# A change to a kernel

A Trainium2 kernel in raw Bass. Each change is traced through the code before it is run; then its result is given, and at the end why.

## The inputs

From the reference program:

~~~python
D_MODEL = 1024
BATCH = 1
SEQ = 1024
DEPTH = 1
DEC_BATCH = 1
DEC_SEQ = 32
PAST_LEN = 128
CHUNK = 64
Q_BLOCK = 128
T_BLOCK = 256
N_MEM = 256
EPS = 1e-6
NEG_INF = -1e30
MLA_HEADS = 8
MLA_Q_LORA = 384
MLA_KV_LORA = 256
MLA_NOPE = 64
MLA_ROPE = 32
MLA_V = 64
ROPE_THETA = 10000.0
MLA_SCALE = (MLA_NOPE + MLA_ROPE) ** -0.5
DIFF_HEADS = 8
DIFF_DH = 32
DIFF_V = 2 * DIFF_DH
DIFF_SCALE = DIFF_DH ** -0.5
MEM_HEADS = 4
MEM_DH = 128
MEM_SCALE = MEM_DH ** -0.5
PEER_HEADS = 8
PEER_NKEYS = 128
PEER_EXPERTS = PEER_NKEYS * PEER_NKEYS
PEER_DKEY = 256
PEER_HALF = PEER_DKEY // 2
PEER_TOPK = 16
BR_A = MLA_HEADS * MLA_V
BR_B = DIFF_HEADS * DIFF_V
BR_M = MEM_HEADS * MEM_DH
IN_SIZES = (MLA_Q_LORA, MLA_KV_LORA, MLA_ROPE, DIFF_HEADS * 2 * DIFF_DH, DIFF_HEADS * 2 * DIFF_DH, BR_B, BR_M)
IN_WIDTH = MLA_Q_LORA + MLA_KV_LORA + MLA_ROPE + 3 * DIFF_HEADS * 2 * DIFF_DH + BR_M
kernel_name = "streaming_hybrid_mla_diffattn_peer_step"
~~~

The reference program's inputs, by name, type and shape:

~~~text
x_prompt: float32 [1, 1024, 1024]
x_sample: float32 [1, 32, 1024]
cache_mla_ckv: float32 [1, 1, 128, 256]
cache_mla_krope: float32 [1, 1, 128, 32]
cache_diff_k: float32 [1, 1, 128, 8, 64]
cache_diff_v: float32 [1, 1, 128, 8, 64]
cache_mem_k: float32 [1, 1, 256, 4, 128]
cache_mem_v: float32 [1, 1, 256, 4, 128]
mem_prompt: float32 [1, 256, 1024]
norm_mix: float32 [1, 1024]
w_in: float32 [1, 1024, 2720]
mla_q_norm: float32 [1, 384]
w_uq: float32 [1, 384, 768]
mla_kv_norm: float32 [1, 256]
w_uk: float32 [1, 256, 512]
w_uv: float32 [1, 256, 512]
diff_lq1: float32 [1, 32]
diff_lk1: float32 [1, 32]
diff_lq2: float32 [1, 32]
diff_lk2: float32 [1, 32]
diff_subln: float32 [1, 64]
norm_mem: float32 [1, 1024]
w_mem_kv: float32 [1, 1024, 1024]
w_br_a: float32 [1, 512, 1024]
w_br_b: float32 [1, 512, 1024]
w_br_m: float32 [1, 512, 1024]
w_gate: float32 [1, 1024, 3072]
b_gate: float32 [1, 3072]
w_o: float32 [1, 1024, 1024]
norm_ffn: float32 [1, 1024]
peer_wq: float32 [1, 1024, 2048]
peer_subkeys: float32 [1, 8, 2, 128, 128]
peer_u: float32 [1, 16384, 1024]
peer_v: float32 [1, 16384, 1024]
norm_final: float32 [1024]
~~~

## The kernel

This version passes the check below. Parts that the changes do not touch are left out, as marked.

~~~python
import itertools
from contextlib import ExitStack
import numpy as np
import concourse.bass as bass
from concourse import mybir
F32 = mybir.dt.float32
I32 = mybir.dt.int32
U32 = mybir.dt.uint32
ALU = mybir.AluOpType
ACT = mybir.ActivationFunctionType
AX = mybir.AxisListType.X
P = 128
D = 1024
DC = D // P
SEQ, DEC, PAST = 1024, 32, 128
TOK = SEQ + DEC
TILES = -(-TOK // P)
ROWS = TILES * P
PAD_ROWS = ROWS + 2 * P
CACHE = ROWS
KEYS = ROWS + PAST
MEM = 256
EPS = 1e-6
HEADS = 8
NOPE, ROPE, VD = 64, 32, 64
QK = NOPE + ROPE
# ... lines 27 to 34 left out
TOPK = 16
KEY_TILES = SEQ // P
SAMPLE = KEY_TILES
SAMPLE_KEYS = PAST + DEC
# ... lines 39 to 41 left out
BRANCHES = 3
# ... lines 43 to 46 left out
Z_DK, Z_DV, Z_MQ = Z_DQ + BR, Z_DQ + 2 * BR, Z_DQ + 3 * BR
HALF_BR = BR // 2
# ... lines 49 to 63 stand in the diff
def sums(counts):
    return [sum(counts[:i]) for i in range(len(counts))]
def reach(eng, sem, value, base=0):
    if value > 0:
        eng.wait_ge(sem, base + value)
class InputsOrder:
    def __init__(self, sp):
        nt = sp.nt
        wide = [("dq", b) for b in range(4)] + [("mq", b) for b in range(4)]
        for name in ("dk", "dv"):
            for half in range(2):
                for i in range(nt):
                    wide.append((name, 2 * i + half))
        narrow = [(name, i) for i in range(nt) for name in ("lat", "ups", "heads")]
        self.units = []
        for k in range(max(len(wide), len(narrow))):
            self.units += wide[k:k + 1] + narrow[k:k + 1]
        at = self.units.index(("dk", 2 * nt - 1)) + 1
        self.units[at:at] = [("dkturn", i) for i in range(nt)]
        mm = [(name, i) for i in range(nt) for name in ("cq", "kv")]
        turn = [("h", 2 * i + j) for i in range(nt) for j in range(2)]
        for name, i in self.units:
            if name == "ups":
                mm += [(part, i) for part in ("q0", "q1", "k", "v")]
            elif name in ("dq", "mq", "dk", "dv"):
                mm.append((name, i))
            elif name == "lat":
                turn += [("cqT", i), ("kvT", i)]
            elif name == "heads":
                turn += [("kT", 2 * i), ("kT", 2 * i + 1), ("qT", 2 * i), ("qT", 2 * i + 1)]
            else:
                turn.append(("dkT", i))
        self.mm = {key: n for n, key in enumerate(mm)}
        self.turn = {key: n for n, key in enumerate(turn)}
        self.on_dve = [key[0] in ("cq", "kv") for key in mm]
        self.taken = [sum(d == self.on_dve[n] for d in self.on_dve[:n + 1]) for n in range(len(mm))]
        self.by_act = len(mm) - sum(self.on_dve)
        self.by_dve = sum(self.on_dve)
        self.turns, self.mms = len(turn), len(mm)
        self.chunk_end = []
        for c in range(len(A_CHUNKS)):
            if c < 2:
                key = (("cq", "kv")[c], nt - 1)
            else:
                name, half = ("dq", "mq", "dk", "dv")[(c - 2) // 2], (c - 2) % 2
                key = (name, 2 * half + 1) if name in ("dq", "mq") else (name, 2 * (nt - 1) + half)
            self.chunk_end.append(self.mm[key])
class AttendOrder:
    BLOCKS = 4
    def __init__(self, sp):
        self.nt, self.jobs, self.slots = sp.nt, [], []
        for g in range(PAIRS):
            for kind, heads in (("mla", 2), ("diff", 2), ("mem", 1)):
                for u in range(heads):
                    for t in sp.tiles:
                        keys = MEM if kind == "mem" else (t + 1) * P if t < KEY_TILES else SAMPLE_KEYS
                        self.jobs.append((g, kind, u, t, keys, len(self.slots)))
                        self.slots += [kind] * (2 if kind == "diff" else 1)
        self.n = len(self.jobs) // PAIRS
        self.last = {k: max(i for i, j in enumerate(self.jobs[:self.n]) if j[1] == k) for k in ("mla", "diff", "mem")}
        self.o_groups = -(-sp.nt // self.BLOCKS)
        self.turn, self.o_turn, self.turns = {}, {}, 0
        for j in range(len(self.jobs) + 2):
            if j < len(self.jobs):
                self.turn[j] = self.turns
                self.turns += self.groups(j)
            if j % self.n == 1 and j > self.n:
                self.o_turn[j // self.n - 1] = self.turns
                self.turns += 3 * self.o_groups
        self.mixed = list(itertools.accumulate(int(j[1] == "diff") for j in self.jobs))
        self.shifted = list(itertools.accumulate(int(k == "diff") for k in self.slots))
        self.k_in = 48 if sp.sample else 16
        self.mems = 1 + sp.sample
# ... lines 137 to 140 left out
A_OF = [InputsOrder(sp) for sp in SPANS]
C_OF = [AttendOrder(sp) for sp in SPANS]
UNITS = 2 * BRANCHES
# ... lines 144 to 149 stand in the diff
U_SLOTS = GROUPS_ALL * TOPK
BLOCK = 2 * TOPK
V_LAG = 48
STEPS = U_SLOTS + V_LAG + 4
# ... lines 154 to 163 stand in the diff
        self.memory()
        self.semaphores()
        self.counts()
    def memory(self):
        nc = self.nc
        def sb(ctx, name, shape, dt=F32):
            return ctx.enter_context(nc.sbuf_tensor(name, shape, dt))
# ... lines 171 to 181 left out
        self.A, self.C, self.D, self.E, self.F = [], [], [], [], []
# ... lines 183 to 190 left out
        for sp in SPANS:
# ... lines 192 to 194 left out
            with ExitStack() as outer:
                first = sb(outer, f"DF_w{sp.i}", [P, DC, 2 * P]), sb(outer, f"DF_w_br{sp.i}", [P, 4, 2 * P])
# ... lines 197 to 210 left out
        self.ps_s = [psum(f"scores{i}", D) for i in range(2)]
        self.ps_t, self.ps_o, self.ps_y = psum("turn", 512), psum("o", 512), psum("y_sum", D)
        self.ps_m = [self.ps_s[i // 2][:, 512 * (i % 2):512 * (i % 2 + 1)] for i in range(4)]
        self.ps_2 = [self.ps_t[:, :], self.ps_o[:, :]]
    def inputs_memory(self, ctx, sp, sb):
        m, i, nt = {}, sp.i, sp.nt
        m["hT"] = sb(ctx, f"A_hT{i}", [P, DC, sp.width])
# ... lines 218 to 220 left out
        m["kv"] = [sb(ctx, f"A_kv{i}_{t}", [P, KV_LORA + ROPE]) for t in range(nt)]
        m["krr"] = sb(ctx, f"A_krr{i}", [P, nt, ROPE])
        m["cqT"], m["kvT"] = sb(ctx, f"A_cqT{i}", [P, Q_LORA]), sb(ctx, f"A_kvT{i}", [P, KV_LORA])
        m["ms"], m["root"], m["rs"] = (sb(ctx, f"A_{n}{i}", [P, 3 * nt]) for n in ("ms", "root", "rs"))
# ... lines 225 to 230 stand in the diff
            m["xt"] = [sb(inner, f"A_xt{i}_{k}", [P, D]) for k in range(2)]
            m["xn"] = [sb(inner, f"A_xn{i}_{k}", [P, D]) for k in range(2)]
        m["flat"] = [sb(ctx, f"A_flat{i}_{k}", [P, 512]) for k in range(2)]
        m["q_sb"], m["k_sb"] = sb(ctx, f"A_q_sb{i}", [P, HEADS, QK]), sb(ctx, f"A_k_sb{i}", [P, HEADS, QK])
# ... lines 235 to 249 left out
        m, i, nt = {}, sp.i, sp.nt
# ... lines 251 to 265 left out
        m["oT"] = {k: sb(ctx, f"C_oT_{k}{i}", [P, nt, P]) for k in ("mla", "diff", "mem")}
# ... lines 267 to 270 left out
    def merge_memory(self, ctx, sp, sb, first):
        m, i = {}, sp.i
        m["hT"], m["oT"] = sb(ctx, f"D_hT{i}", [P, DC, sp.n]), sb(ctx, f"D_oT{i}", [P, BRANCHES * 4, sp.n])
        m["w_gate"] = [first[0]] + [sb(ctx, f"D_w_gate{i}_{b}", [P, DC, 2 * P]) for b in range(1, BRANCHES)]
        m["w_br"] = [first[1]] + [sb(ctx, f"D_w_br{i}_{b}", [P, 4, 2 * P]) for b in range(1, BRANCHES)]
        m["gate"] = [sb(ctx, f"D_gate{i}_{k}", [P, sp.n]) for k in range(2)]
        m["part"], m["acc"] = sb(ctx, f"D_part{i}", [P, sp.n]), [sb(ctx, f"D_acc{i}_{k}", [P, sp.n]) for k in range(2)]
        return m
    def out_memory(self, ctx, sp, sb):
# ... lines 280 to 286 stand in the diff
    def score_memory(self, ctx, sp, sb, first):
        m, i = {}, sp.i
        m["w_q"] = [first[0], sb(ctx, f"F_w_q{i}_1", [P, DC, QUERY])]
        m["skT"] = [first[1][:, 0:2, 0:P], sb(ctx, f"F_skT{i}_1", [P, 2, P])]
        m["qT"] = [sb(ctx, f"F_qT{i}_{k}", [P, 2, sp.n]) for k in range(2)]
        m["sc"] = [sb(ctx, f"F_sc{i}_{k}", [P, sp.nt, QUERY]) for k in range(2)]
# ... lines 293 to 296 left out
        self.h2 = [keep(f"G_h2_{i}", [P, D]) for i in range(2)]
        self.x1, self.g_fin = keep("G_x1", [P, D]), keep("G_g_fin", [P, D])
        self.zw = [keep(f"G_zw{i}", [P, 4 * QUADS * 32]) for i in range(2)]
        self.sc = [keep(f"G_sc{i}", [P, 2, P]) for i in range(2)]
# ... lines 301 to 328 left out
        self.a_x, self.a_w, self.a_up, self.a_g = two("a_x"), two("a_w"), sem("a_up"), sem("a_g")
# ... lines 330 to 334 left out
        self.a_k_out, self.a_q_out, self.a_dkT_out = sem("a_k_out"), sem("a_q_out"), sem("a_dkT_out")
# ... lines 336 to 345 left out
        self.d_h, self.d_o, self.d_w = sem("d_h"), sem("d_o"), [sem(f"d_w{b}") for b in range(BRANCHES)]
        self.d_projected, self.d_opened, self.d_gated = sem("d_projected"), sem("d_opened"), sem("d_gated")
        self.e_w, self.e_g, self.e_x, self.e_out = [sem(f"e_w{c}") for c in range(DC)], sem("e_g"), two("e_x"), two("e_out")
        self.e_projected, self.e_added, self.e_squares, self.e_roots = (
            sem(n) for n in ("e_projected", "e_added", "e_squares", "e_roots"))
        self.e_normed, self.e_turned, self.e_turn_out = sem("e_normed"), sem("e_turned"), sem("e_turn_out")
        self.f_w, self.f_out = two("f_w"), two("f_out")
# ... lines 353 to 355 left out
        self.sc_in, self.h2_in, self.x1_in, self.y_out = two("g_sc_in"), two("g_h2_in"), sem("g_x1_in"), sem("g_y_out")
# ... lines 357 to 360 left out
        self.dotted, self.group_dotted, self.gelu_done = sem("g_dotted"), sem("g_group_dotted"), sem("g_gelu_done")
        self.w_turned, self.z_made, self.weighed = sem("g_w_turned"), sem("g_z_made"), sem("g_weighed")
        self.y_taken, self.squares, self.roots, self.y_ready = (sem(n) for n in ("g_y_taken", "g_squares", "g_roots", "g_y_ready"))
    def counts(self):
        nts = [sp.nt for sp in SPANS]
        self.nt0 = sums(nts)
# ... lines 367 to 378 left out
        self.e_out0 = [sums([32 * ((n + 1 - i) // 2) for n in nts]) for i in range(2)]
        self.f_sc0 = sums([2 * HEADS * n // 2 for n in nts])
        self.f_out0 = sums([16 * (1 + sp.sample) * HEADS // 2 for sp in SPANS])
    def ticks(self):
        out = []
        for sp in SPANS:
# ... lines 385 to 396 left out
        return out
    def plan(self):
# ... lines 399 to 405 stand in the diff
            turn = min(first, done + int((goal - done) * dense / (dense + scoring))) if sp.i else 0
            sofar, heads = 0.0, 0
            for name, cost in own:
# ... lines 409 to 419 left out
        for _ in dense:
# ... lines 421 to 425 left out
        for _ in steps:
# ... lines 427 to 429 left out
        for sp in SPANS:
# ... lines 431 to 437 left out
    def open_stage(self, sp_eng, i, name):
        at = AT[i, name]
# ... lines 440 to 446 left out
    def pool(self, pool):
# ... lines 448 to 467 left out
        for k in range(U_SLOTS + V_LAG):
            if k < U_SLOTS:
# ... lines 470 to 472 left out
                if k >= SLOTS_G:
                    pool.wait_ge(self.dotted, k - SLOTS_G + 1)
# ... lines 475 to 485 left out
    def gather(self, pool, buf, table, rows, signal):
        pool.indirect_dma_start(out=buf[:, :], out_offset=None, in_=table,
                                in_offset=bass.IndirectOffsetOnAxis(ap=rows, axis=0)).then_inc(signal, 16)
# ... lines 489 to 495 stand in the diff
            eng.wait_ge(self.a_mm, self.a_mm0[sp.i] + A_OF[sp.i].chunk_end[c - 2] + 1)
        w = self.a["w_in"].rearrange("(c p) n -> p c n", p=P)
        eng.dma_start(self.A[sp.i]["w_in"][c % 2][:, :, 0:n], w[:, :, lo:lo + n]).then_inc(self.a_w[c % 2], 16)
    def first_inputs(self, eng, sp):
        self.load_x(eng, sp, 0)
        eng.dma_start(self.A[sp.i]["g_mix"][:, :], self.a["norm_mix"].to_broadcast([P, D])).then_inc(self.a_g, 16)
# ... lines 502 to 505 left out
    def inputs_sp(self, eng, sp):
        m, o, a, s, i, nt = self.A[sp.i], A_OF[sp.i], self.a, self.s, sp.i, sp.nt
# ... lines 508 to 510 left out
        if i == 0:
# ... lines 512 to 517 left out
            eng.dma_start(self.b_gate[:, :, :], a["b_gate"].rearrange("p (b e) -> p b e", e=DC)).then_inc(self.consts_in, 16)
# ... lines 519 to 527 left out
        eng.dma_start(s["hT"].rearrange("c p n -> p c n")[:, :, sp.cols], m["hT"][:, :, :]).then_inc(self.a_h_out, 16)
# ... lines 529 to 532 left out
        def taken(key):
# ... lines 534 to 540 stand in the diff
                eng.dma_start(s["krope"][own, :], m["krr"][:, u, :]).then_inc(self.a_kv_out, 16)
            elif name == "ups":
                taken(("v", u))
                eng.dma_start(s["vm"][own, :], m["v_sb"][:, :]).then_inc(self.a_v_out, 16)
            elif name == "heads":
# ... lines 546 to 552 stand in the diff
                eng.dma_start(s[name + "T"][u, :, sp.cols], m["flat"][k % 2][:, 0:sp.width]).then_inc(self.a_flat_out[k % 2], 16)
                if u % 2:
# ... lines 555 to 561 stand in the diff
                if name == "dk" and t == nt - 1:
                    self.load_w_in(eng, sp, 8 + half)
            else:
                turned(("dkT", u))
                eng.dma_start(s["dkT"].rearrange("c p n -> p c n")[:, :, own], m["dkT"][:, :, :]).then_inc(self.a_dkT_out, 16)
# ... lines 567 to 572 left out
        eng.wait_ge(self.a_q_out, 16 * done)
# ... lines 574 to 577 left out
    def inputs_pe(self, pe, sp):
        m, o, i, nt = self.A[sp.i], A_OF[sp.i], sp.i, sp.nt
# ... lines 580 to 590 left out
        def product(key, lhs, rhs):
# ... lines 592 to 597 left out
            width = rhs[0].shape[-1]
# ... lines 599 to 662 left out
        m, o, i, nt = self.A[sp.i], A_OF[sp.i], sp.i, sp.nt
# ... lines 664 to 679 left out
        def take(key, dst, width, scale=1.0):
# ... lines 681 to 729 left out
        m, o, i, nt = self.A[sp.i], A_OF[sp.i], sp.i, sp.nt
# ... lines 731 to 827 left out
        cache = slice(CACHE, CACHE + PAST)
# ... lines 829 to 899 left out
        def copy(dst, width, top=P):
# ... lines 901 to 948 left out
    def banks(self, sp):
# ... lines 950 to 952 left out
    def attend_sp(self, eng, sp):
        m, o, a, s, i = self.C[sp.i], C_OF[sp.i], self.a, self.s, sp.i
        self.open_stage(eng, i, "attend")
# ... lines 956 to 970 stand in the diff
        for g in range(PAIRS):
            done = self.c_job0[i] + (g - 1) * o.n
            for u in range(2):
                if g:
                    scored(g - 1, u)
                eng.dma_start(m["q_mla"][u][0:QK, :], s["qT"][2 * g + u, :, sp.cols]).then_inc(self.c_mla[u], 16)
# ... lines 977 to 982 left out
            eng.dma_start(m["q_diff"][:, :], s["dqT"][g, :, sp.cols]).then_inc(self.c_diff, 16)
# ... lines 984 to 987 left out
            eng.dma_start(m["q_mem"][:, :], s["mqT"][g, :, sp.cols]).then_inc(self.c_mem, 16)
# ... lines 989 to 997 left out
    def attend_pe(self, pe, sp):
        m, o, i, nt = self.C[sp.i], C_OF[sp.i], sp.i, sp.nt
        ident, jobs = self.ident, o.jobs
        ps_t, ps_o = self.banks(sp)
        banks = len(ps_t)
        self.enter(pe, i, "attend")
        def free_slot(at):
# ... lines 1005 to 1007 left out
            if o.slots[at] == "diff":
                pe.wait_ge(self.c_shifted, 2 * self.c_mix0[i] + o.shifted[at])
            else:
                pe.wait_ge(self.c_exped, self.c_slot0[i] + at + 1)
        def scores(j):
            g, kind, u, t, keys, slot = jobs[j]
            if t == sp.tiles[0]:
                if kind == "mla":
                    pe.wait_ge(self.c_mla[u], self.c_mla0[i] + (g + 1) * (16 + o.k_in))
                elif kind == "diff":
# ... lines 1018 to 1025 stand in the diff
                n = min(512, keys - c)
                for k in range(o.slots_of(j)):
                    if kind == "mla":
# ... lines 1029 to 1039 left out
        def turn(j, n):
            _, kind, _, _, keys, slot = jobs[j]
# ... lines 1042 to 1046 left out
            probs, at, c = m["probs"][slot % 6], o.turn[j] + n, o.BLOCKS * P * n
# ... lines 1048 to 1052 left out
        def weigh(j):
            g, kind, u, t, keys, _ = jobs[j]
# ... lines 1055 to 1058 left out
            blocks = -(-keys // P)
            for b in range(blocks):
                w = min(P, keys - b * P)
# ... lines 1062 to 1068 stand in the diff
            last.then_inc(self.c_weighed, 1)
        def turn_o(g):
            at = o.o_turn[g]
            for kind in ("mla", "diff", "mem"):
                if kind == "diff":
                    pe.wait_ge(self.c_normed, PAIRS * i + g + 1)
                else:
                    pe.wait_ge(self.c_taken, self.c_job0[i] + g * o.n + o.last[kind] + 1)
                for c in range(o.o_groups):
                    bank_free(at)
                    for b in range(o.BLOCKS * c, min(o.BLOCKS * c + o.BLOCKS, nt)):
                        lo = (b - o.BLOCKS * c) * P
# ... lines 1081 to 1100 left out
    def attend_act(self, act, sp):
        m, o, i, s, nt = self.C[sp.i], C_OF[sp.i], sp.i, self.s, sp.nt
        jobs = o.jobs
        ps_t, _ = self.banks(sp)
        banks = len(ps_t)
        self.enter(act, i, "attend")
        def exp(j):
            _, kind, _, _, keys, slot = jobs[j]
            act.wait_ge(self.c_maxed, self.c_job0[i] + j + 1)
            for k in range(o.slots_of(j)):
                col, at = 2 * (j % 4) + k, slot + k
# ... lines 1112 to 1160 left out
    def attend_dve(self, dve, sp):
        m, o, i, nt = self.C[sp.i], C_OF[sp.i], sp.i, sp.nt
        jobs = o.jobs
        _, ps_o = self.banks(sp)
        banks = len(ps_o)
        self.enter(dve, i, "attend")
        def maximum(j):
            _, kind, u, t, keys, slot = jobs[j]
            col = 2 * (j % 4)
            dve.wait_ge(self.c_scored, self.c_slot0[i] + slot + 1)
            if kind == "diff":
                for k in range(2):
                    if k:
                        dve.wait_ge(self.c_scored, self.c_slot0[i] + slot + 2)
                    lo = D - P - t * P if t < KEY_TILES else D - P - PAST
# ... lines 1176 to 1186 left out
        def mix(j):
            _, kind, _, _, keys, slot = jobs[j]
# ... lines 1189 to 1191 left out
            first, second = m["probs"][slot % 6], m["probs"][(slot + 1) % 6]
# ... lines 1193 to 1198 left out
            dve.scalar_tensor_tensor(out=first[:, 0:keys], in0=second[:, 0:keys], scalar=m["coef"][:, col:col + 1],
                                     in1=first[:, 0:keys], op0=ALU.mult, op1=ALU.add).then_inc(self.c_mixed, 1)
        def take_o(j):
            g, kind, u, t, _, _ = jobs[j]
# ... lines 1203 to 1205 left out
            dve.wait_ge(self.c_weighed, self.c_job0[i] + j + 1)
            if kind != "diff":
# ... lines 1208 to 1214 stand in the diff
        def square_o():
            dve.drain()
# ... lines 1217 to 1220 left out
            dve.tensor_scalar(m["o_ms"][:, :], o_rs[:, :], 1.0 / VD, EPS, ALU.mult, ALU.add).then_inc(self.c_squares, 1)
# ... lines 1222 to 1253 left out
            norm_o(PAIRS - 1)
        dve.drain().then_inc(self.dve_left, 1)
# ... lines 1256 to 1268 stand in the diff
    def load_merge(self, eng, sp, g, b):
        m, a, cols = self.D[sp.i], self.a, slice(2 * P * g, 2 * P * (g + 1))
# ... lines 1271 to 1273 left out
        eng.dma_start(m["w_gate"][b][:, :, :], w[:, :, cols]).then_inc(self.d_w[b], 16)
        w = a[("w_br_a", "w_br_b", "w_br_m")[b]].rearrange("(c p) n -> p c n", p=P)
        eng.dma_start(m["w_br"][b][:, :, :], w[:, :, cols]).then_inc(self.d_w[b], 16)
    def merge_pe(self, pe, sp):
        m, i, n = self.D[sp.i], sp.i, sp.n
        self.enter(pe, i, "merge")
        pe.wait_ge(self.d_h, 16 * (i + 1))
# ... lines 1281 to 1329 left out
    def load_w_o(self, eng, m, chunks):
        for c in chunks:
            eng.dma_start(m["w_o"][c][:, :], self.a["w_o"][c * P:(c + 1) * P, :]).then_inc(self.e_w[c], 16)
# ... lines 1333 to 1351 stand in the diff
        store(nt - 1)
        self.load_score(eng, sp, 0)
        for k in range(min(2, nt)):
            eng.wait_ge(self.e_out[k], self.e_out0[k][i] + 32 * ((nt + 1 - k) // 2))
    def out_pe(self, pe, sp):
        m, i, nt = self.E[sp.i], sp.i, sp.nt
        mergedT, ident = self.D[sp.i]["mergedT"], self.ident
        self.enter(pe, i, "out")
        def project(t):
            if t >= 2:
                pe.wait_ge(self.e_added, self.nt0[i] + t - 1)
# ... lines 1363 to 1386 left out
        m, i, nt = self.E[sp.i], sp.i, sp.nt
# ... lines 1388 to 1398 left out
    def out_dve(self, dve, sp):
        m, i, nt = self.E[sp.i], sp.i, sp.nt
        self.enter(dve, i, "out")
        dve.wait_ge(self.e_g, 16 * (i + 1))
        for t in range(nt):
            r, p, n = sp.rows[t], t % 2, self.nt0[i] + t
            x1, h2 = m["x1"][p], m["h2"][p]
            dve.wait_ge(self.e_x[p], self.e_x0[p][i] + 16 * (t // 2 + 1))
            if t >= 2:
# ... lines 1408 to 1414 stand in the diff
            dve.drain().then_inc(self.e_squares, 1)
            dve.wait_ge(self.e_roots, n + 1)
# ... lines 1417 to 1420 left out
            yield
        dve.drain().then_inc(self.dve_left, 1)
# ... lines 1423 to 1429 stand in the diff
        self.load_score(eng, sp, 1)
        for h in range(HEADS):
# ... lines 1432 to 1435 left out
            dst = groups[:, h, sp.tiles[0]:sp.tiles[0] + prompt, :]
            eng.dma_start(dst, m["sc"][h % 2][:, 0:prompt, :]).then_inc(self.f_out[h % 2], 16)
            if sp.sample:
# ... lines 1439 to 1445 stand in the diff
    def load_score(self, eng, sp, h):
# ... lines 1447 to 1451 left out
    def score_pe(self, pe, sp):
        m, i, nt, n = self.F[sp.i], sp.i, sp.nt, sp.n
        self.enter(pe, i, "score")
        for h in range(HEADS):
            w, skT, qT = m["w_q"][h % 2], m["skT"][h % 2], m["qT"][h % 2]
# ... lines 1457 to 1479 left out
        m, i, nt, n = self.F[sp.i], sp.i, sp.nt, sp.n
# ... lines 1481 to 1491 left out
        m, i, nt = self.F[sp.i], sp.i, sp.nt
        self.enter(dve, i, "score")
        per = 16 * (1 + sp.sample)
# ... lines 1495 to 1501 left out
                dve.tensor_copy(m["sc"][h % 2][0:r, t, :], self.ps_m[2 + k % 2][0:r, 0:QUERY]).then_inc(self.f_s_out, 1)
            yield
        dve.drain().then_inc(self.dve_left, 1)
    def rank(self, dve, m, piece):
        sc, rest, best1, pos1, best, sel = self.sc[m % 2], self.rest, self.best1, self.pos1, self.best, self.sel
# ... lines 1507 to 1536 left out
        else:
# ... lines 1538 to 1553 left out
            cols = slice(TOPK * (m % 2), TOPK * (m % 2 + 1))
# ... lines 1555 to 1564 left out
    def weigh(self, dve, n):
        b = n // 2
        cols = slice(TOPK * (n % 2), TOPK * (n % 2 + 1))
# ... lines 1568 to 1574 left out
    def experts_dve(self, dve):
        dve.wait_ge(self.made, 9)
        for m in range(AHEAD):
            for piece in range(4):
# ... lines 1579 to 1591 stand in the diff
                                         scale=1.0, scalar=0.0, op0=ALU.mult, op1=ALU.add,
                                         accum_out=self.dots[n % 2][:, c:c + 1]).then_inc(self.dotted, 1)
                if c == TOPK - 1:
# ... lines 1595 to 1605 left out
            if k - 1 in finish:
                self.finish_norm(dve, finish[k - 1])
            yield
# ... lines 1609 to 1615 stand in the diff
                                 op0=ALU.mult, op1=ALU.add, accum_out=self.ms[:, :]).then_inc(self.y_taken, 1)
        dve.drain().then_inc(self.squares, 1)
    def finish_norm(self, dve, t):
# ... lines 1619 to 1623 left out
        dve.scalar_tensor_tensor(out=self.x1[:, :], in0=self.x1[:, :], scalar=self.rs[:, 0:1], in1=self.g_fin[:, :],
                                 op0=ALU.mult, op1=ALU.mult).then_inc(self.y_ready, 1)
    def rows_of(self, t):
        if t == SAMPLE:
# ... lines 1628 to 1672 stand in the diff
        if b >= 2:
            act.wait_ge(self.weighed, QUADS * (b - 1))
        src = self.wT[b % 2][:, :].rearrange("p (g i) -> p g i", i=QUADS)
# ... lines 1676 to 1679 left out
    def experts_act(self, act):
# ... lines 1681 to 1683 left out
        self.load_h2(act, 0)
# ... lines 1685 to 1691 stand in the diff
                act.wait_ge(self.group_dotted, n)
                act.activation(self.gelus[(n - 1) % 2][:, :], self.dots[(n - 1) % 2][:, :], ACT.Gelu).then_inc(self.gelu_done, 1)
            if c == 2 and n % 2 == 0 and 2 <= n <= GROUPS_ALL:
                self.spread(act, n // 2 - 1)
            if c == 8 and n + AHEAD + 1 < GROUPS_ALL:
# ... lines 1697 to 1716 stand in the diff
        for k in range(STEPS):
            v = k - V_LAG
            if v >= 0 and v % 4 == 3 and v < U_SLOTS:
                self.weigh_rows(pe, v // 4)
# ... lines 1721 to 1740 stand in the diff
    for _ in range(n):
        yield
def build(nc, a, outs):
# ... lines 1744 to 1749 left out
    with ExitStack() as ctx:
# ... lines 1751 to 1753 left out
        def _(pool):
            k.pool(pool)
        @block.sync
        def _(sp):
            k.weave(k.dense(k.inputs_sp, k.memory_sp, k.attend_sp, k.merge_sp, k.out_sp, k.score_sp, sp), idle(sp, STEPS + AHEAD))
        @block.tensor
        def _(pe):
            k.weave(k.dense(k.inputs_pe, k.memory_pe, k.attend_pe, k.merge_pe, k.out_pe, k.score_pe, pe), k.experts_pe(pe))
        @block.scalar
        def _(act):
            k.weave(k.dense(k.inputs_act, k.memory_act, k.attend_act, k.merge_act, k.out_act, k.score_act, act), k.experts_act(act))
        @block.vector
        def _(dve):
# ... lines 1767 to 1786 left out
    x_all = np.zeros((PAD_ROWS, D), np.float32)
# ... lines 1788 to 1811 left out
    prompt, sample = (1, 1, SEQ), (1, 1, DEC)
# ... lines 1813 to 1818 left out
~~~

## The check

Each version is built for the chip and then run in the instruction-level simulator with its race detector on. The run must end, and the outputs must be finite and agree with the reference within bounds. A version can fail by a data race, a semaphore race, a deadlock, NaN or inf, wrong values, a read of memory that it has not written, or a refusal by the build. The simulator fills memory that was never written with NaN and refuses most reads of bytes that still belong to an earlier tile.

## Change 1, to the kernel above

~~~diff
--- before.py
+++ after.py
@@ -49,15 +49,19 @@
 A_CHUNKS = [(Z_CQ, Q_LORA), (Z_KV, KV_LORA + ROPE)]
 A_CHUNKS += [(lo + HALF_BR * i, HALF_BR) for lo in (Z_DQ, Z_MQ, Z_DK, Z_DV) for i in range(2)]
 class Span:
-    def __init__(self, i, first, end):
-        self.i, self.tiles, self.nt = i, list(range(first, end)), end - first
-        self.lo, self.hi = first * P, min(TOK, end * P)
-        self.n, self.width = self.hi - self.lo, (end - first) * P
-        self.sample = self.hi == TOK
-        self.keys = SEQ if self.sample else self.hi
-        self.rows = [min(P, TOK - t * P) for t in self.tiles]
+    def __init__(self, i, tiles, place):
+        self.i, self.tiles, self.nt, self.place = i, list(tiles), len(tiles), place
+        self.sample = SAMPLE in tiles
+        self.prompt = self.nt - self.sample
+        self.rows = [min(P, TOK - t * P) for t in tiles]
+        self.lo, self.n, self.width = place * P, sum(self.rows), self.nt * P
+        self.keys = (max(t for t in tiles if t < SAMPLE) + 1) * P
         self.cols = slice(self.lo, self.lo + self.width)
-SPANS = [Span(i, lo, hi) for i, (lo, hi) in enumerate(((0, 1), (1, 3), (3, 6), (6, TILES)))]
+    def own(self, k):
+        return slice(self.tiles[k] * P, (self.tiles[k] + 1) * P)
+RUNS = ((0,), (1, 2, 3, SAMPLE), (4, 5, 6, 7))
+SPANS = [Span(i, run, sum(len(r) for r in RUNS[:i])) for i, run in enumerate(RUNS)]
+ORDER = [t for run in RUNS for t in run]
 STAGES = [(sp.i, name) for sp in SPANS for name in ("inputs", "memory", "attend", "merge", "out", "score")
           if name != "memory" or sp.i == 0]
 AT = {stage: i for i, stage in enumerate(STAGES)}
@@ -144,6 +148,7 @@
 D_UNITS = (DC // 2) * UNITS
 O_WIDTH = {"mla": VD, "diff": VD, "mem": MDH}
 W_O_HEAD = 3
+W_O_EARLY = 416
 BELOW_W_O = 23400
 SLOTS_G = 8
 GROUPS_ALL = KEY_TILES * HEADS + 2
@@ -154,10 +159,14 @@
 AHEAD = 1
 GOAL = 24 + 4 * TOPK
 QUADS = BLOCK // 4
+GROUP = [(at, t, h) for at, t in enumerate(ORDER) for h in range(2 if t == SAMPLE else HEADS)]
+FIRST = [next(n for n, g in enumerate(GROUP) if g[0] == at) for at in range(TILES)] + [GROUPS_ALL]
+H2_LOADED = [sum(64 if t == SAMPLE else 16 for t in ORDER[at % 2:at + 1:2]) for at in range(TILES)]
+PIECES = [sum(64 if t == SAMPLE else 256 for t in ORDER[:at]) for at in range(TILES + 1)]
 def span_of(t):
     return next(sp for sp in SPANS if t in sp.tiles)
-def tile_end(t):
-    return (min(4 * t + 3, 32) + 1) * BLOCK - 1 + V_LAG if t < SAMPLE else U_SLOTS - 1 + V_LAG
+def tile_end(at):
+    return FIRST[at + 1] * TOPK - 1 + V_LAG
 class Kernel:
     def __init__(self, nc, ctx, a, s):
         self.nc, self.a, self.s, self.ctx = nc, a, s, ctx
@@ -225,6 +234,8 @@
         m["v_sb"] = sb(ctx, f"A_v_sb{i}", [P, BR])
         m["row"] = [sb(ctx, f"A_row{i}_{t}", [P, BR]) for t in range(nt)]
         m["dkT"] = sb(ctx, f"A_dkT{i}", [P, 4, P])
+        if nt == 4:
+            sb(ctx, f"A_above_scores{i}", [P, 896])
         m["w_in"] = [sb(ctx, f"A_w_in{i}_{k}", [P, DC, Q_LORA if k == 0 else KV_LORA + ROPE]) for k in range(2)]
         with ExitStack() as inner:
             m["g_mix"] = sb(inner, f"A_g_mix{i}", [P, D])
@@ -280,7 +291,7 @@
         m, i = {}, sp.i
         m["w_o"] = self.w_o_head + [sb(ctx, f"E_w_o{i}_{c}", [P, D]) for c in range(W_O_HEAD, DC)]
         m["g_ffn"] = sb(ctx, f"E_g_ffn{i}", [P, D])
-        for n in ("xt", "x1", "h2"):
+        for n in ("x1", "h2"):
             m[n] = [sb(ctx, f"E_{n}{i}_{k}", [P, D]) for k in range(2)]
         m["ms"], m["root"], m["rs"] = (sb(ctx, f"E_{n}{i}", [P, 2]) for n in ("ms", "root", "rs"))
         return m
@@ -399,7 +410,7 @@
         ticks, out, done = self.ticks(), [], 0
         for sp in SPANS:
             own = [(name, cost) for i, name, cost in ticks if i == sp.i]
-            first = AHEAD + P * sp.tiles[0] - 24
+            first = AHEAD + TOPK * FIRST[sp.place] - 24
             goal = 2 * HEADS + 5 if sp.i == 0 else first + GOAL
             scoring = sum(cost for name, cost in own if name == "score")
             dense = sum(cost for _, cost in own) - scoring
@@ -489,7 +500,7 @@
     def load_x(self, eng, sp, t):
         if t >= 2:
             eng.wait_ge(self.a_normed, self.nt0[sp.i] + t - 1)
-        eng.dma_start(self.A[sp.i]["xt"][t % 2][:, :], self.a["x_all"][sp.lo + t * P:sp.lo + (t + 1) * P, :]).then_inc(self.a_x[t % 2], 16)
+        eng.dma_start(self.A[sp.i]["xt"][t % 2][:, :], self.a["x_all"][sp.own(t), :]).then_inc(self.a_x[t % 2], 16)
     def load_w_in(self, eng, sp, c):
         lo, n = A_CHUNKS[c]
         if c >= 2:
@@ -534,7 +545,7 @@
             n = o.mm[key]
             eng.wait_ge(self.a_act, self.a_act0[i] + o.taken[n])
         for name, u in o.units:
-            own = slice(sp.lo + u * P, sp.lo + (u + 1) * P)
+            own = sp.own(u // 2 if name in ("dk", "dv") else u % nt)
             if name == "lat":
                 eng.wait_ge(self.a_lat, self.nt0[i] + u + 1)
                 eng.dma_start(s["ckv"][own, :], m["kv"][u][:, 0:KV_LORA]).then_inc(self.a_kv_out, 16)
@@ -546,7 +557,7 @@
                 turned(("kT", 2 * u + 1))
                 eng.dma_start(s["kT"].rearrange("c p n -> p c n")[:, :, own], m["kT"][0:QK, :, :]).then_inc(self.a_k_out, 16)
                 turned(("qT", 2 * u + 1))
-                eng.dma_start(s["qT"].rearrange("c p n -> p c n")[:, :, own], m["qT"][0:QK, :, :]).then_inc(self.a_q_out, 16)
+                eng.dma_start(s["qT"].rearrange("c p n -> p c n")[:, :, sp.lo + u * P:sp.lo + (u + 1) * P], m["qT"][0:QK, :, :]).then_inc(self.a_q_out, 16)
             elif name in ("dq", "mq"):
                 taken((name, u))
                 k = (4 if name == "mq" else 0) + u
@@ -555,7 +566,6 @@
                     self.load_w_in(eng, sp, 4 + 2 * (name == "mq") + u // 2)
             elif name in ("dk", "dv"):
                 t, half = divmod(u, 2)
-                own = slice(sp.lo + t * P, sp.lo + (t + 1) * P)
                 taken((name, u))
                 if half:
                     eng.dma_start(s[name][own, :], m["row"][t][:, :]).then_inc(self.a_row_out, 16)
@@ -956,15 +966,15 @@
         def tiles(src):
             return src.rearrange("(t p) n -> p t n", p=P)
         def load_keys(buf, top, src, c, signal):
-            parts = [(0, 0, sp.keys)] + [(SEQ, CACHE, PAST), (SEQ + PAST, SEQ, DEC)] * sp.sample
+            parts = [(0, 0, sp.keys)] + [(sp.keys, CACHE, PAST), (sp.keys + PAST, SEQ, DEC)] * sp.sample
             for lo, src_lo, n in parts:
                 eng.dma_start(buf[0:top, lo:lo + n], src[c, :, src_lo:src_lo + n]).then_inc(signal, 16)
         def load_values(buf, rows, cache, g, signal):
             cols = slice(g * P, (g + 1) * P)
             eng.dma_start(buf[:, 0:sp.keys // P, :], tiles(rows[0:sp.keys, :])[:, :, cols]).then_inc(signal, 16)
             if sp.sample:
-                eng.dma_start(buf[:, KEY_TILES, :], cache[:, cols]).then_inc(signal, 16)
-                eng.dma_start(buf[0:DEC, KEY_TILES + 1, :], rows[SEQ:TOK, cols]).then_inc(signal, 16)
+                eng.dma_start(buf[:, sp.keys // P, :], cache[:, cols]).then_inc(signal, 16)
+                eng.dma_start(buf[0:DEC, sp.keys // P + 1, :], rows[SEQ:TOK, cols]).then_inc(signal, 16)
         def scored(g, u):
             j = g * o.n + u * o.nt + o.nt - 1
             eng.wait_ge(self.c_scored, self.c_slot0[i] + o.jobs[j][5] + 1)
@@ -1018,8 +1028,8 @@
                     pe.wait_ge(self.c_diff, self.c_diff0[i] + (g + 1) * (16 + 2 * o.k_in))
                 else:
                     pe.wait_ge(self.c_mem, self.c_mem0[i] + (g + 1) * (16 + 32 * o.mems))
-            q = slice(t * P - sp.lo, (t + 1) * P - sp.lo)
-            lo = 0 if t < KEY_TILES else SEQ
+            q = slice(sp.tiles.index(t) * P, (sp.tiles.index(t) + 1) * P)
+            lo = 0 if t < SAMPLE else sp.keys
             for k in range(o.slots_of(j)):
                 free_slot(slot + k)
             for c in range(0, keys, 512):
@@ -1062,7 +1072,7 @@
                 if kind == "mem":
                     v = m["v_mem"][:, int(t == SAMPLE), b, :]
                 else:
-                    tile = b if t < KEY_TILES else KEY_TILES + b
+                    tile = b if t < SAMPLE else sp.keys // P + b
                     v = m["v_" + kind][0:w, tile, VD * u:VD * (u + 1)]
                 last = pe.matmul(ps_o[j % banks][:, 0:O_WIDTH[kind]], m["pT"][j % 2][0:w, b * P:(b + 1) * P], v,
                                  start=(b == 0), stop=(b == blocks - 1))
@@ -1208,7 +1218,7 @@
                 dve.reciprocal(m["inv"][:, col:col + 1], m["sums"][:, col:col + 1])
                 dve.drain()
             lo = 0 if kind == "mem" else VD * u
-            dve.tensor_scalar(m["o"][kind][:, t - sp.tiles[0], lo:lo + O_WIDTH[kind]], ps_o[j % banks][:, 0:O_WIDTH[kind]],
+            dve.tensor_scalar(m["o"][kind][:, sp.tiles.index(t), lo:lo + O_WIDTH[kind]], ps_o[j % banks][:, 0:O_WIDTH[kind]],
                               m["inv"][:, col:col + 1], None, ALU.mult).then_inc(self.c_taken, 1)
         heads_view = m["o"]["diff"][:, :, :].rearrange("p t (u v) -> p (t u) v", v=VD)
         o_sq, o_rs = m["o_sq"], m["o_rs"]
@@ -1256,13 +1266,13 @@
     def merge_sp(self, eng, sp):
         m, s, i = self.D[sp.i], self.s, sp.i
         self.open_stage(eng, i, "merge")
-        eng.dma_start(m["hT"][:, :, :], s["hT"].rearrange("c p n -> p c n")[:, :, sp.lo:sp.hi]).then_inc(self.d_h, 16)
-        eng.dma_start(m["oT"][:, :, :], s["oT"].rearrange("c p n -> p c n")[:, :, sp.lo:sp.hi]).then_inc(self.d_o, 16)
+        eng.dma_start(m["hT"][:, :, :], s["hT"].rearrange("c p n -> p c n")[:, :, sp.lo:sp.lo + sp.n]).then_inc(self.d_h, 16)
+        eng.dma_start(m["oT"][:, :, :], s["oT"].rearrange("c p n -> p c n")[:, :, sp.lo:sp.lo + sp.n]).then_inc(self.d_o, 16)
         for g in range(DC // 2):
             for b in range(BRANCHES):
                 if g or b:
                     self.load_merge(eng, sp, g, b)
-                if g == 0 and b == BRANCHES - 1:
+                if g == 0 and b == BRANCHES - 1 and sp.n <= W_O_EARLY:
                     self.load_w_o(eng, self.E[i], range(W_O_HEAD))
                 yield
                 yield
@@ -1333,19 +1343,19 @@
     def out_sp(self, eng, sp):
         m, a, s, i, nt = self.E[sp.i], self.a, self.s, sp.i, sp.nt
         self.open_stage(eng, i, "out")
-        self.load_w_o(eng, m, range(W_O_HEAD, DC))
+        self.load_w_o(eng, m, range(W_O_HEAD if sp.n <= W_O_EARLY else 0, DC))
         eng.dma_start(m["g_ffn"][:, :], a["norm_ffn"].to_broadcast([P, D])).then_inc(self.e_g, 16)
         def store(t):
             eng.wait_ge(self.e_normed, self.nt0[i] + t + 1)
             r = sp.rows[t]
-            own = slice(sp.lo + t * P, sp.lo + t * P + r)
+            own = slice(sp.tiles[t] * P, sp.tiles[t] * P + r)
             eng.dma_start(s["x1"][own, :], m["x1"][t % 2][0:r, :]).then_inc(self.e_out[t % 2], 16)
             eng.dma_start(s["h2"][own, :], m["h2"][t % 2][0:r, :]).then_inc(self.e_out[t % 2], 16)
         for t in range(nt):
             if t >= 2:
-                eng.wait_ge(self.e_added, self.nt0[i] + t - 1)
+                eng.wait_ge(self.e_out[t % 2], self.e_out0[t % 2][i] + 32 * (t // 2))
             r = sp.rows[t]
-            eng.dma_start(m["xt"][t % 2][0:r, :], a["x_all"][sp.lo + t * P:sp.lo + t * P + r, :]).then_inc(self.e_x[t % 2], 16)
+            eng.dma_start(m["x1"][t % 2][0:r, :], a["x_all"][sp.tiles[t] * P:sp.tiles[t] * P + r, :]).then_inc(self.e_x[t % 2], 16)
             if t:
                 store(t - 1)
             yield
@@ -1408,7 +1418,7 @@
                 dve.wait_ge(self.e_out[p], self.e_out0[p][i] + 32 * (t // 2))
                 dve.wait_ge(self.e_turned, 2 * (n - 1))
             dve.wait_ge(self.e_projected, n + 1)
-            dve.tensor_tensor(x1[0:r, :], self.ps_s[p][0:r, :], m["xt"][p][0:r, :], ALU.add).then_inc(self.e_added, 1)
+            dve.tensor_tensor(x1[0:r, :], self.ps_s[p][0:r, :], x1[0:r, :], ALU.add).then_inc(self.e_added, 1)
             dve.drain()
             dve.tensor_tensor_reduce(out=h2[0:r, :], in0=x1[0:r, :], in1=x1[0:r, :], scale=1.0 / D, scalar=EPS,
                                      op0=ALU.mult, op1=ALU.add, accum_out=m["ms"][0:r, p:p + 1])
@@ -1423,7 +1433,7 @@
     def score_sp(self, eng, sp):
         m, s, i, nt = self.F[sp.i], self.s, sp.i, sp.nt
         self.open_stage(eng, i, "score")
-        prompt = nt - sp.sample
+        prompt = sp.prompt
         scores = 2 * nt // 2
         groups = s["sc"][0:KEY_TILES * HEADS, :, :].rearrange("(t h) p n -> p h t n", h=HEADS)
         sample_rows = s["sc"].rearrange("g p n -> (g p) n")
@@ -1439,7 +1449,7 @@
                 row = h * DEC + KEY_TILES * HEADS * P
                 eng.dma_start(sample_rows[row:row + DEC, :], m["sc"][h % 2][0:DEC, nt - 1, :]).then_inc(self.f_out[h % 2], 16)
             yield
-        if not sp.sample:
+        if i + 1 < len(SPANS):
             self.first_inputs(eng, SPANS[i + 1])
         for k in range(2):
             eng.wait_ge(self.f_out[k], self.f_out0[i] + 16 * (1 + sp.sample) * HEADS // 2)
@@ -1579,13 +1589,13 @@
                 self.rank(dve, m, piece)
             self.gate(dve, m)
             yield
-        finish = {tile_end(t) + 2: t for t in range(TILES)}
+        finish = {tile_end(at) + 2: at for at in range(TILES)}
         for k in range(STEPS):
             n, c = divmod(k, TOPK)
             if k < U_SLOTS:
-                t = min(n // HEADS, SAMPLE)
-                if n % HEADS == 0 and c == 0:
-                    dve.wait_ge(self.h2_in[t % 2], 16 * (t // 2 + 1) if t < SAMPLE else 16 * (t // 2 + 4))
+                t = GROUP[n][0]
+                if n == FIRST[t] and c == 0:
+                    dve.wait_ge(self.h2_in[t % 2], H2_LOADED[t])
                 slot = k % SLOTS_G
                 dve.wait_ge(self.u_in[slot], 16 * (k // SLOTS_G + 1))
                 dve.tensor_tensor_reduce(out=self.u_rows[slot][:, :], in0=self.u_rows[slot][:, :], in1=self.h2[t % 2][:, :],
@@ -1609,7 +1619,7 @@
     def finish_sum(self, dve, t):
         x1 = self.x1
         dve.wait_ge(self.weighed, (tile_end(t) + 1 - V_LAG) // 4)
-        dve.wait_ge(self.x1_in, 256 * (t + 1) if t < SAMPLE else 256 * t + 64)
+        dve.wait_ge(self.x1_in, PIECES[t + 1])
         dve.tensor_tensor(x1[:, :], self.ps_y[:, :], x1[:, :], ALU.add)
         dve.drain()
         dve.tensor_tensor_reduce(out=self.ps_y[:, :], in0=x1[:, :], in1=x1[:, :], scale=1.0 / D, scalar=EPS,
@@ -1628,45 +1638,48 @@
             return [(32 * c, 8 * c) for c in range(4)]
         return [(32 * c + 8 * q, 32 * q + 8 * c) for c in range(4) for q in range(4)]
     def load_scores(self, act, m):
-        t, h = (m // HEADS, m % HEADS) if m < HEADS * KEY_TILES else (SAMPLE, 4 * (m % HEADS) + 3)
+        _, t, h = GROUP[m]
         sp = span_of(t)
         per = 16 * (1 + sp.sample)
-        act.wait_ge(self.f_out[h % 2], self.f_out0[sp.i] + per * (h // 2 + 1))
+        last = 4 * h + 3 if t == SAMPLE else h
+        act.wait_ge(self.f_out[last % 2], self.f_out0[sp.i] + per * (last // 2 + 1))
         if t == SAMPLE:
-            act.wait_ge(self.f_out[1 - h % 2], self.f_out0[sp.i] + per * (h // 2 + 1))
+            act.wait_ge(self.f_out[1 - last % 2], self.f_out0[sp.i] + per * (last // 2 + 1))
         if m >= 2:
             act.wait_ge(self.scores_read, m - 1)
-        act.dma_start(self.sc[m % 2][:, :, :].rearrange("p j n -> p (j n)"), self.s["sc"][m, :, :]).then_inc(self.sc_in[m % 2], 16)
+        act.dma_start(self.sc[m % 2][:, :, :].rearrange("p j n -> p (j n)"), self.s["sc"][HEADS * t + h, :, :]).then_inc(self.sc_in[m % 2], 16)
     def rows_stored(self, act, t):
         sp = span_of(t)
-        k = t - sp.tiles[0]
+        k = sp.tiles.index(t)
         act.wait_ge(self.e_out[k % 2], self.e_out0[k % 2][sp.i] + 32 * (k // 2 + 1))
-    def load_h2(self, act, t):
+    def load_h2(self, act, at):
+        t = ORDER[at]
         self.rows_stored(act, t)
-        if t >= 2:
-            act.wait_ge(self.dotted, P * (t - 1))
-        buf = self.h2[t % 2]
+        if at >= 2:
+            act.wait_ge(self.dotted, TOPK * FIRST[at - 1])
+        buf = self.h2[at % 2]
         if t == SAMPLE:
             for q in range(4):
-                act.dma_start(buf[DEC * q:DEC * (q + 1), :], self.s["h2"][SEQ:TOK, :]).then_inc(self.h2_in[t % 2], 16)
+                act.dma_start(buf[DEC * q:DEC * (q + 1), :], self.s["h2"][SEQ:TOK, :]).then_inc(self.h2_in[at % 2], 16)
         else:
-            act.dma_start(buf[:, :], self.s["h2"][t * P:(t + 1) * P, :]).then_inc(self.h2_in[t % 2], 16)
-    def load_x1(self, act, t):
+            act.dma_start(buf[:, :], self.s["h2"][t * P:(t + 1) * P, :]).then_inc(self.h2_in[at % 2], 16)
+    def load_x1(self, act, at):
+        t = ORDER[at]
         self.rows_stored(act, t)
-        if t:
-            act.wait_ge(self.y_out, 256 * t)
-        for at, row in self.rows_of(t):
-            act.dma_start(self.x1[at:at + 8, :], self.s["x1"][t * P + row:t * P + row + 8, :]).then_inc(self.x1_in, 16)
-    def store_y(self, act, t):
-        act.wait_ge(self.y_ready, t + 1)
-        for at, row in self.rows_of(t):
-            lo = P + t * P + row
-            act.dma_start(self.s["y"][lo:lo + 8, :], self.x1[at:at + 8, :]).then_inc(self.y_out, 16)
+        if at:
+            act.wait_ge(self.y_out, PIECES[at])
+        for lo, row in self.rows_of(t):
+            act.dma_start(self.x1[lo:lo + 8, :], self.s["x1"][t * P + row:t * P + row + 8, :]).then_inc(self.x1_in, 16)
+    def store_y(self, act, at):
+        act.wait_ge(self.y_ready, at + 1)
+        for lo, row in self.rows_of(ORDER[at]):
+            to = P + ORDER[at] * P + row
+            act.dma_start(self.s["y"][to:to + 8, :], self.x1[lo:lo + 8, :]).then_inc(self.y_out, 16)
     def gate_exp(self, act, m):
         act.wait_ge(self.gate_max, m + 1)
         act.activation(self.egate[:, :], self.best[:, :], ACT.Exp, bias=self.nbest[:, 0:1], accum_out=self.esum[:, 0:1]).then_inc(self.gate_exped, 1)
     def spread(self, act, b):
-        z, first = self.zw[b % 2], 4 if b == 32 else 0
+        z, first = self.zw[b % 2], 4 if GROUP[2 * b][1] == SAMPLE else 0
         act.wait_ge(self.w_turned, b + 1)
         if b == 0:
             act.wait_ge(self.zeroed, 2)
@@ -1685,7 +1698,9 @@
         self.load_scores(act, 1)
         self.gate_exp(act, 0)
         yield
-        finish = {tile_end(t) + 2: t for t in range(TILES)}
+        finish = {tile_end(at) + 2: at for at in range(TILES)}
+        h2_at = {TOPK * FIRST[at] - 20: at for at in range(1, TILES)}
+        x1_at = {TOPK * FIRST[at] + 58: at for at in range(TILES)}
         for k in range(STEPS):
             n, c = divmod(k, TOPK)
             if c == 0 and 1 <= n <= GROUPS_ALL:
@@ -1697,20 +1712,17 @@
                 self.load_scores(act, n + AHEAD + 1)
             if c == 5 and n + AHEAD < GROUPS_ALL:
                 self.gate_exp(act, n + AHEAD)
-            t = n // HEADS
-            if n % HEADS == 6 and c == 12 and t + 1 < TILES:
-                self.load_h2(act, t + 1)
-            if n % HEADS == 6 and c == 5 and t < KEY_TILES:
-                self.load_x1(act, t)
-            if k == tile_end(KEY_TILES - 1) + 6:
-                self.load_x1(act, SAMPLE)
+            if k in h2_at:
+                self.load_h2(act, h2_at[k])
+            if k in x1_at:
+                self.load_x1(act, x1_at[k])
             if k in finish:
                 act.wait_ge(self.squares, finish[k] + 1)
                 act.activation(self.root[:, :], self.ms[:, :], ACT.Sqrt).then_inc(self.roots, 1)
             if k - 2 in finish:
                 self.store_y(act, finish[k - 2])
             yield
-        act.wait_ge(self.y_out, 256 * KEY_TILES + 64)
+        act.wait_ge(self.y_out, PIECES[TILES])
     def experts_pe(self, pe):
         for _ in range(AHEAD):
             yield
@@ -1721,20 +1733,20 @@
             yield
     def weigh_rows(self, pe, quad):
         b, i = divmod(quad, QUADS)
-        t = min(b // 4, SAMPLE)
+        at = GROUP[2 * b][0]
+        first, last_of = 2 * b == FIRST[at] and i == 0, 2 * b + 2 == FIRST[at + 1] and i == QUADS - 1
         if i == 0:
             pe.wait_ge(self.z_made, b + 1)
-            if b % 4 == 0 and t:
-                pe.wait_ge(self.y_taken, t)
-        first, last_of = b % 4 == 0 and i == 0, (b % 4 == 3 or b == 32) and i == QUADS - 1
+        if first and at:
+            pe.wait_ge(self.y_taken, at)
         for c in range(4):
             v = 4 * quad + c
             pe.wait_ge(self.v_in[v % SLOTS_G], 16 * (v // SLOTS_G + 1))
         for half in range(2):
             cols = slice(512 * half, 512 * (half + 1))
             for c in range(4):
-                at = (c * QUADS + i) * 32
-                last = pe.matmul(self.ps_y[32 * c:32 * (c + 1), cols], self.zw[b % 2][:, at:at + 32],
+                lo = (c * QUADS + i) * 32
+                last = pe.matmul(self.ps_y[32 * c:32 * (c + 1), cols], self.zw[b % 2][:, lo:lo + 32],
                                  self.v_rows[(4 * quad + c) % SLOTS_G][:, cols], start=first, stop=last_of)
         last.then_inc(self.weighed, 1)
 def idle(eng, n):
~~~

### Trace

1. Hunks in order.
 - `Span` now takes a tile list and a place. `RUNS` gives (0), (1,2,3,8), (4,5,6,7), and `ORDER` is 0,1,2,3,8,4,5,6,7.
 - `W_O_EARLY = 416`; the tables `GROUP`, `FIRST`, `H2_LOADED`, `PIECES`; `tile_end` takes a place.
 - A pad of 896 floats stands before `A_w_in` when `nt == 4`.
 - `E_xt` goes; x is loaded into `E_x1`.
 - `plan` takes `FIRST[sp.place]`.
 - `load_x` and the stores of ckv, krope, vm, kT, dk, dv and dkT go by tile number; `qT` goes by place.
 - Attend: the cache keys move from column `SEQ` to `sp.keys`; `sp.tiles.index(t)` replaces subtraction.
 - Merge and out: slices by `sp.n`, conditional early `w_o`, new wait on `e_out`, add in place.
 - Score: `prompt`, and the `first_inputs` condition.
 - Experts: `h2`, `x1`, `y`, scores, `spread` and `weigh_rows` go by place.

2. Span numbers. Span 0: lo 0, n 128. Span 1: lo 128, n 3·128+32 = 416, width 512, keys (3+1)·128 = 512, sample True. Span 2: lo 640, n 512, width 512, keys 1024. Columns end at 640+512 = 1152 = `ROWS`, and `CACHE` starts there. The placed columns 0..128, 128..640, 640..1152 neither overlap nor touch the cache.

3. Do query and key layouts agree? `kT`, `dkT`, `ckv`, `vm` and `dv` lie by tile, and `load_keys` reads `0:sp.keys` by tile: span 1 needs tiles 0..3 and span 2 needs 0..7, all written by then. `qT`, `dqT`, `mqT` and merge's `hT` lie by place, read with `sp.cols` or `sp.lo:sp.lo + sp.n`. In `scores`, tile 8 gives `index` 3, columns 384..512. The `own` expression uses `u % nt`, so `dq` with u = 3 and nt = 1 indexes tile 0 without an error, and those units do not use `own`.

4. Sample keys. Parts for span 1 are (0,0,512), (512,1152,128), (640,1024,32): three transfers, 48, equal to `k_in`. Products start at `lo = sp.keys` = 512, and values at tile 512//128 + b = 4 and 5, which `load_values` fills. `jobs` gives 160 keys; the last block has w = 32, matching `buf[0:DEC, ...]`. The buffer declarations are left out. A semaphore base summed over spans must include the sample factor where the sample adds transfers of its own, now that span 2 follows; `f_out0` visibly does, with 64 for span 0 and 128 for span 1. The `c_` bases are left out.

5. Is a width of 512 legal? One fp32 bank is 2 KiB, and the Trainium skill on PSUM limits one matmul to 512 output columns. Merge and score at n = 512 fit exactly, and `flat` is declared 512 wide.

6. Space. Dropping `E_xt` saves 8 KiB while `nt == 4` enlarges A, D and F. The pad costs 3584 bytes and raises `w_in`, `g_mix` and `xt`, which `first_inputs` fills during the previous score stage. Declarations are left out on both sides, so no total can be formed. For span 2, `w_o` chunks 0..2 load only after `open_stage(..., "out")`, so they cannot meet D buffers; `e_w[c]` still gets one increment of 16 per span.

7. Can the DMA into `x1` overwrite an unstored row? At t = 2 the queue waits `e_out[0]` for e_out0 + 32, both stores of `store(0)`. That store was issued in trip t = 1, before the wait. At t = 3 it waits for `store(1)`, issued in trip 2. No circular wait: `store(0)` needs `e_normed`, fed from x tile 0 and `w_o`, both already requested. Can the h2 store alone meet the wait? No, 32 needs both transfers, and the next store pair for that parity is issued later on this queue. DVE waits `e_x[p]` before the add. The removed `e_added` wait guarded `xt`, which no longer exists; `out_pe` keeps its own. The add has one PSUM input and one SBUF input with output on exactly that same SBUF region, element for element, so reading and writing in place is sound.

8. Score. Span 1: `prompt` 3, destination tiles 1..4, sample row from `m["sc"][..][0:DEC, 3, :]`. `first_inputs` runs for spans 0 and 1 and stops at the last. The old `not sp.sample` would have skipped span 2, and it is replaced.

9. Group tables. `FIRST` = 0,8,16,24,32,34,42,50,58,66. All are even, so a block of two groups never straddles tiles; the sample is b = 16. `H2_LOADED[4]` = 16+16+64 = 96 and `H2_LOADED[6]` = 112. `PIECES[5]` = 1024+64 = 1088; the last is 8·256+64 = 2112.

10. Buffer reuse in the experts. Place 5 loads h2 at step 34·16−20 = 524 and waits `dotted` 16·FIRST[4] = 512, the end of place 3 in buffer 1. Place 6 at 652 waits 544, the end of the sample. x1: place 4 loads at 570 after `store_y(3)` at step 559+2+2 = 563; place 5 loads at 602 after 591+4 = 595. The last finish is 1103+2 and its store 1107, inside STEPS = 1056+48+4 = 1108. Each wait's producer is issued earlier on that queue, so no self-wait arises.

11. Score loads. The sample's group 0 has `last` 3: f_out[1] waits base + 32·2, and f_out[0] the same, covering heads 0..3. Group 34 (tile 4, head 0) is requested at n = 32, c = 8, step 520, or 521 with AHEAD; `plan` has `first` = 1+544−24 = 521. The old formula gave the same distance, so the weave keeps its margin.

12. Does a sample block in the middle leave stale weights? `zw[0]` serves b = 16 and then b = 18. Sample weights of all four partition groups belong in one 8-column group, whereas prompt weights occupy one group each. If `spread` copied only selected quadrants, sample entries would survive into b = 18. The writing lines are left out. The printed `first` of 4 against 0 looks like an offset into a second set of four selectors, which would rewrite the whole view every block. That stays open without deciding lines.

13. `ps_y`: place 5 starts with `first` true at b = 17 after `y_taken` ≥ 5, incremented only once `finish_sum` has consumed the sample. `finish_sum` covers all 128 rows; unloaded sample rows of x1 hold finite older data, and place 5 reloads all 16 pieces. `H2_LOADED` demands all four copies for the sample.

14. Weighing. Waits, counts and layouts agree in every printed place. The riskiest new access is the DMA into `E_x1`, closed by `eng.wait_ge(self.e_out[t % 2], ...)`. The remaining doubts are space and `spread`'s unseen lines, with stale weights (wrong values) next in line. The forecast is a pass.

Verdict before the run: it passes the check (chance of passing: 77 in 100).

### Result

The version passed the check. It also gave the right result on a Trainium2 chip.

## Why change 1 passed

A near version produced NaN or inf:

~~~text
NonfiniteError: scratch_qT has 12288 nan elements, 25%
~~~

From that version to this one:

~~~diff
--- before.py
+++ after.py
@@ -235,4 +235,6 @@
         m["row"] = [sb(ctx, f"A_row{i}_{t}", [P, BR]) for t in range(nt)]
         m["dkT"] = sb(ctx, f"A_dkT{i}", [P, 4, P])
+        if nt == 4:
+            sb(ctx, f"A_above_scores{i}", [P, 896])
         m["w_in"] = [sb(ctx, f"A_w_in{i}_{k}", [P, DC, Q_LORA if k == 0 else KV_LORA + ROPE]) for k in range(2)]
         with ExitStack() as inner:
@@ -556,5 +558,5 @@
                 eng.dma_start(s["kT"].rearrange("c p n -> p c n")[:, :, own], m["kT"][0:QK, :, :]).then_inc(self.a_k_out, 16)
                 turned(("qT", 2 * u + 1))
-                eng.dma_start(s["qT"].rearrange("c p n -> p c n")[:, :, own], m["qT"][0:QK, :, :]).then_inc(self.a_q_out, 16)
+                eng.dma_start(s["qT"].rearrange("c p n -> p c n")[:, :, sp.lo + u * P:sp.lo + (u + 1) * P], m["qT"][0:QK, :, :]).then_inc(self.a_q_out, 16)
             elif name in ("dq", "mq"):
                 taken((name, u))
~~~

The easiest place to break was the layout of the scratch `qT`. Spans are now lists of tiles, and span 1 holds tiles 1, 2, 3 and 8. Keys and values are stored by tile number through `own`, but queries are loaded by place: `eng.dma_start(m["q_mla"][u][0:QK, :], s["qT"][2 * g + u, :, sp.cols])`, with `sp.cols` 128 to 640 in span 1. The passing version stores with `sp.lo + u * P:sp.lo + (u + 1) * P`, so u = 3 (tile 8) lands in columns 512 to 640 and the load finds every column written.

The near version stored `qT` at `own`. Tiles 1 to 3 filled columns 128 to 512, and tile 8 went to 1024 to 1152. Columns 512 to 640 would not be written before span 2. Per head that is 96 × 128 = 12288 elements out of 96 × 512 = 49152, exactly the 25% in the message. The message names `scratch_qT`; that the refused access is this load is likely, though the sizes fit it precisely.

The deciding rule comes from the code: a writer and a reader of one scratch must use the same index map. The simulator's NaN filling makes the unwritten part visible.

The trace in hindsight. The forecast was right. Step 3 decided it, placing `qT` by place and keys by tile. Step 10 has one false phrase: "Each wait's producer is issued earlier on that queue". `dotted` is incremented by the Vector engine in `experts_dve`, and `rows_stored` waits on `e_out`, raised by stores from the sync queue; only the `y_out` stores come from ScalarE's own queue. Its step numbers (524, 570, 602, 1107) recount correctly. Step 8's "destination tiles 1..4" holds only as slice bounds: with `prompt` 3 the tiles written are 1, 2 and 3. Step 4's unseen `c_` bases, step 6's space and step 12's unseen `spread` lines rested on left-out code; the pass settles them for this check, and the chip run gave the right result. Step 14 named the `E_x1` load as riskiest, while the near version broke at `qT`.

To carry over. When tiles are regrouped so that a span's place differs from its tile numbers, compare for each scratch tensor the index map of its store with that of its load, using the span whose tiles are not consecutive.
